# A change to a kernel

A Trainium2 kernel in raw Bass. Each change is traced through the code before it is run; then its result is given, and at the end why.

## The inputs

From the reference program:

~~~python
D_MODEL = 2048
BATCH = 1
SEQ = 256
DEPTH = 2
MEM_LEN = 256
N_MIXERS = 2
HEAD_DIM = 128
MIX_WIDTH = D_MODEL
CROSS_HEADS = 4
CROSS_WIDTH = CROSS_HEADS * HEAD_DIM
TOK_WIDTH = MIX_WIDTH - CROSS_WIDTH
CONV_WIDTH = 3
DIFF_HEAD_DIM = 64
DIFF_HEADS = TOK_WIDTH // (2 * DIFF_HEAD_DIM)
IN_WIDTH = 3 * TOK_WIDTH + CROSS_WIDTH + MIX_WIDTH
ROPE_THETA = 10000.0
RMS_EPS = 1e-6
Q_BLOCK = 128
NEG_BIG = -1e30
N_CONV_LAYERS = (DEPTH + 1) // 2
N_DIFF_LAYERS = DEPTH // 2
kernel_name = "hybrid_shortconv_diffattn_memxattn"
_drawn_inputs = setup_inputs
def setup_inputs(seed: int = 0) -> dict:
    key = jax.random.key(seed)
    ks = jax.random.split(key, 14)
    f32 = jnp.float32
    x = jax.random.normal(ks[0], (BATCH, SEQ, D_MODEL), f32)
    mem = jax.random.normal(ks[1], (BATCH, MEM_LEN, D_MODEL), f32)
    offsets = jax.random.randint(ks[2], (BATCH, 1), 0, 1024, dtype=jnp.int32)
    positions = offsets + jnp.arange(SEQ, dtype=jnp.int32)[None, :]
    pre_norm = 1.0 + 0.05 * jax.random.normal(ks[3], (DEPTH, D_MODEL), f32)
    post_norm = 1.0 + 0.05 * jax.random.normal(ks[4], (DEPTH, D_MODEL), f32)
    mem_norm = 1.0 + 0.05 * jax.random.normal(ks[5], (DEPTH, D_MODEL), f32)
    w_in = jax.random.normal(ks[6], (DEPTH, D_MODEL, IN_WIDTH), f32) * D_MODEL ** -0.5
    w_kv_mem = jax.random.normal(ks[7], (DEPTH, D_MODEL, 2 * CROSS_WIDTH), f32) * D_MODEL ** -0.5
    w_out = jax.random.normal(ks[8], (DEPTH, MIX_WIDTH, D_MODEL), f32) * MIX_WIDTH ** -0.5
    conv_w = jax.random.normal(ks[9], (N_CONV_LAYERS, TOK_WIDTH, CONV_WIDTH), f32) * CONV_WIDTH ** -0.5
    diff_lambda = 0.1 * jax.random.normal(ks[10], (N_DIFF_LAYERS, 4, DIFF_HEAD_DIM), f32)
    diff_subln = 1.0 + 0.05 * jax.random.normal(ks[11], (N_DIFF_LAYERS, 2 * DIFF_HEAD_DIM), f32)
    return {"x": x, "mem": mem, "positions": positions, "pre_norm": pre_norm,
            "post_norm": post_norm, "mem_norm": mem_norm, "w_in": w_in,
            "w_kv_mem": w_kv_mem, "w_out": w_out, "conv_w": conv_w,
            "diff_lambda": diff_lambda, "diff_subln": diff_subln}
def setup_inputs(seed=0):
    import zlib
    import numpy as np
    out = dict(_drawn_inputs(seed))
    spreads = {}
    factors = {'mem_norm': 8.0, 'diff_lambda': 4.473, 'diff_subln': 8.0}
    for name, (base, spread) in spreads.items():
        noise = np.random.default_rng([zlib.crc32(name.encode()), seed]).standard_normal(out[name].shape)
        drawn = base * np.exp(spread * noise) if base else spread * noise
        out[name] = __import__('jax').numpy.asarray(drawn.astype(out[name].dtype))
    for name, factor in factors.items():
        out[name] = (out[name] * factor).astype(out[name].dtype)
    return out
~~~

## The kernel

This version passes the check below. Parts that the changes do not touch are left out, as marked.

~~~python
import math
import numpy as np
import concourse.bass as bass
from concourse import mybir
D_MODEL, SEQ, MEM_LEN, DEPTH = 2048, 256, 256, 2
HEAD_DIM, CROSS_HEADS, DIFF_DIM, CONV_WIDTH = 128, 4, 64, 3
CROSS_WIDTH = CROSS_HEADS * HEAD_DIM
TOK_WIDTH = D_MODEL - CROSS_WIDTH
ROPE_THETA, RMS_EPS, NEG_BIG = 10000.0, 1e-6, -1e30
P = 128
KT = D_MODEL // P
TT = SEQ // P
BCOLS = 256
ACOLS = 512
UNIT = 1024
SLOTS = 4
B_UNITS = KT * BCOLS // UNIT
A_UNITS = KT * ACOLS // UNIT
B_KT = KT // B_UNITS
K_KT = UNIT // CROSS_WIDTH
A_KT = KT // A_UNITS
PAIRS = TOK_WIDTH // BCOLS
QM_COL = 3 * TOK_WIDTH
GATE_COL = QM_COL + CROSS_WIDTH
XGATE_COL = GATE_COL + TOK_WIDTH
OUT0_ORDER = [0, 2, 4, 6, 12, 14, 8, 10]
# ... lines 27 to 33 stand in the diff
PI_BELOW = 3.1415925
G_KM0, U_KM0 = 0, 0
G_VM0, U_VM0 = 2, 8
G_QM0, U_QM0 = 3, 16
G_XG0, U_XG0 = 5, 24
# ... lines 39 to 53 left out
    def __init__(self, eng, sem, base=0):
        self.eng, self.sem, self.base, self.n = eng, sem, base, 0
# ... lines 56 to 62 left out
def build(nc, x_in, mem_in, positions, pre_norm, post_norm, mem_norm, w_in, w_kv_mem, w_out,
# ... lines 64 to 73 left out
    XB = sb("memT_split", [P, KT, 2 * MEM_LEN], f32r)
    L1 = nc.alloc_sbuf_tensor_at("layer1_area", [P, KT * 2 * MEM_LEN], f32, offset=xb_at).ap()
    xres = sb("x_residual", [P, TT, D_MODEL])
    s_at = -(-nc.sbuf_base // 32) * 32
    S = sb("stage_area", [P, 2 * D_MODEL])
# ... lines 79 to 82 left out
    kmT = sb("kmT", [P, CROSS_HEADS, MEM_LEN])
    vm = sb("vm", [P, MEM_LEN // P, CROSS_WIDTH])
    qmT_at = -(-nc.sbuf_base // 32) * 32
    qmT = sb("qmT", [P, CROSS_HEADS, SEQ])
    area = sb("layer0_area", [P, D_MODEL + 4])
    small = sb("small_terms", [P, 2, 256])
    xgate = sb("cross_gate0", [P, CROSS_HEADS, SEQ])
    ident = sb("ident", [P, P])
# ... lines 91 to 93 left out
    mem_rstd_row = sb("mem_rstd_row", [P, MEM_LEN])
    gT = sb("normT", [P, 2 * DEPTH * KT])
    cols = sb("columns", [P, 104])
    mem_raw = S.rearrange("p (t d) -> p t d", t=TT)
    y_all = S.rearrange("p (t d) -> p t d", t=TT)
    V = S[:, 0:TT * TOK_WIDTH].rearrange("p (t d) -> p t d", t=TT)
    tanh1 = S[:, 3072:3584].rearrange("p (c t) -> p c t", c=2)
    br1 = S[:, 3584:4096].rearrange("p (c t) -> p c t", c=2)
# ... lines 102 to 109 stand in the diff
    vm_hi, vm_lo = ([f[:, 1024 * i:1024 * (i + 1)].rearrange("p (m e) -> p m e", m=MEM_LEN // P) for f in free]
                    for i in range(2))
    kmT_lo = sb_at("kmT_lo", [P, CROSS_HEADS, MEM_LEN], kmT_at)
    qmT_lo = sb_at("qmT_lo", [P, CROSS_HEADS, SEQ], qmT_at)
    crossT1 = L1[:, 7168:8192].rearrange("p (h t) -> p h t", h=CROSS_HEADS)
    def l1(at):
        return L1[:, at:at + 512]
    qT, qrot, kT, krot = l1(0), l1(512), l1(1024), l1(1536)
    sgate = [l1(2048).rearrange("p (c t) -> p c t", c=2), l1(2560).rearrange("p (c t) -> p c t", c=2)]
    prob = L1[:, 3072:4608].rearrange("p (h m k) -> p h m k", h=2, m=2)
    probT = L1[:, 4608:5376].rearrange("p (h k) -> p h k", h=2)
    prob_blocks = prob[:, :, 1, :]
    QUADRANTS = [(a, b) for a in range(4) for b in range(4)]
# ... lines 123 to 126 left out
    sq_junk = gpost.rearrange("p (t d) -> p t d", t=TT)
    xin = area[:, 0:512].rearrange("p (c t) -> p c t", c=2)
    val0 = area[:, 512:1024].rearrange("p (c t) -> p c t", c=2)
    def rows(a):
        return a.rearrange("p (t c) -> p t c", t=TT)
    def in_rows(a):
        return a.rearrange("p (c t) -> p t c", t=TT)
    xres_flat = xres.rearrange("p t d -> p (t d)")
    tap_slots = [xres_flat[:, 1536 * i:1536 * (i + 1)] for i in range(2)]
    x_rows, tanh_rows = rows(xres_flat[:, 3072:4096]), rows(area[:, 0:1024])
    u_rows, u_before, u_part, b_rows = (rows(S[:, 1024 * i:1024 * (i + 1)]) for i in range(4))
# ... lines 138 to 144 left out
    mem_rstd, x_rstd, y_rstd, both_rstd = cols[:, 4:6], cols[:, 6:8], cols[:, 8:10], cols[:, 4:8]
# ... lines 146 to 153 left out
    ps = nc.alloc_psum_tensor("psum", [P, 8, 512], f32).ap()
    def banks(s):
        return ps[:, 2 * s:2 * s + 2, :]
    score = ps[:, 4:8, :].rearrange("p (m b) c -> p m b c", b=2)
    score1 = score[:, :, 0, :].rearrange("p m (h k) -> p m h k", h=2)
    score0 = score[:, :, 1, 0:256].rearrange("p m (h k) -> p m h k", h=2)
    def sem(name):
        return nc.alloc_semaphore(name)
# ... lines 162 to 167 left out
    x_loaded, misc_loaded = [sem(f"x_loaded{i}") for i in range(TT)], sem("misc_loaded")
    x_again = sem("x_loaded_again")
    mem_rows_loaded, pre_rows_loaded = sem("mem_norm_loaded"), sem("pre_norm_loaded")
    unit_begun = [sem(f"unit{n}_first_half") for n in range(2)]
# ... lines 172 to 177 stand in the diff
    y_squared, y_taken = sem("y_squared"), sem("y_taken")
    ident_step, const_ready = sem("ident_step"), sem("const_ready")
    tr_done, tr_hi, tr_lo = sem("tr_done"), sem("tr_hi"), sem("tr_lo")
# ... lines 181 to 186 left out
    km_ready = sem("km_ready")
    xkeys_hi, xqueries_hi, xkeys_lo, xqueries_lo = (sem("xkeys_hi"), sem("xqueries_hi"), sem("xkeys_lo"),
                                                    sem("xqueries_lo"))
# ... lines 190 to 196 stand in the diff
    rope_done, s_done, max_ready, exp_done = sem("rope_done"), sem("score_done"), sem("max_ready"), sem("exp_done")
    w_ready, blocks_turned, wt_ready = sem("weights_ready"), sem("weight_blocks_turned"), sem("weightsT_ready")
# ... lines 199 to 206 left out
    def _(sp):
        def unit(u, slot, dst, src):
            if not isinstance(u, int) or u >= SLOTS:
                sp.wait_ge(lo_ready, u - SLOTS + 1)
            sp.dma_start(dst, src).then_inc(raw_loaded[slot], 16)
        def column_group(u, w, col, at={}):
            w = w.rearrange("(k p) n -> p k n", p=P)
            for n in range(B_UNITS):
                if n in at:
                    at[n]()
                unit(u + n, n % SLOTS, raw[:, n % SLOTS, :].rearrange("p (k c) -> p k c", k=B_KT),
                     w[:, B_KT * n:B_KT * (n + 1), bass.ds(col, BCOLS)])
        def row_group(u, w, col, order):
            w = w.rearrange("(k p) n -> p k n", p=P)
            for n, k in enumerate(order):
                unit(u + n, n % SLOTS, raw[:, n % SLOTS, :].rearrange("p (k c) -> p k c", k=A_KT),
                     w[:, k:k + A_KT, col:col + ACOLS])
# ... lines 224 to 226 left out
        def load_mem(i):
            part = slice(2 * P * i, 2 * P * (i + 1))
            sp.dma_start(mem_raw[:, :, part], mem_v[:, :, part]).then_inc(mem_loaded[i], 16)
        def load_x(t):
            sp.dma_start(xres[:, t, :], x_v[:, t, :]).then_inc(x_loaded[t], 16)
        def load_rest():
            sp.dma_start(cols[:, 0:2], rope_consts).then_inc(misc_loaded, 16)
            sp.dma_start(subg_raw, diff_subln[0].rearrange("(p a) -> p a", a=1)).then_inc(misc_loaded, 16)
        def first_keys(w):
            w = w.rearrange("(k p) n -> p k n", p=P)[:, :, 0:CROSS_WIDTH]
            for n in range(2):
                load_mem(n)
                sp.dma_start(raw[:, n, 0:CROSS_WIDTH], w[:, 2 * n, :]).then_inc(unit_begun[n], 16)
                sp.dma_start(raw[:, n, CROSS_WIDTH:], w[:, 2 * n + 1, :]).then_inc(raw_loaded[n], 16)
# ... lines 241 to 259 left out
        def shift_tokens(j):
            sp.wait_ge(bank_free, G_MIX + 4 * j + 2)
            for first, last in ((0, 112), (112, P - 1)):
                sp.dma_start(u_before[first + 1:last + 1, :, :], u_rows[first:last, :, :]).then_inc(u_shifted, 16)
# ... lines 264 to 268 left out
        for g in range(4):
            row_group(U_OUT0 + A_UNITS * g, w_out[0], ACOLS * g, OUT0_ORDER)
        memory(1, U_KM1)
        for i in range(2):
            column_group(U_QM1 + B_UNITS * i, w_in[1], QM_COL + BCOLS * i)
        for g in range(3):
            row_group(U_V + A_UNITS * g, w_in[1], 2 * TOK_WIDTH + ACOLS * g, in_order)
        def swap_halves(G, src, dst, loaded):
            sp.wait_ge(bank_free, G + 1)
            for b in range(4):
                o = 32 * (b ^ 1)
                sp.dma_start(dst[32 * b:32 * b + 32, :], src[o:o + 32, :]).then_inc(loaded, 16)
        def pair(p, first=False):
            for g, col in enumerate((0, TOK_WIDTH, GATE_COL)):
                column_group(p * (3 * B_UNITS) + (U_PAIR + B_UNITS * g), w_in[1], p * BCOLS + col)
                if g == 0 and not first:
                    swap_halves(p * 3 + (G_PAIR - 2), kT, krot, krot_loaded)
            swap_halves(p * 3 + G_PAIR, qT, qrot, qrot_loaded)
        pair(0, first=True)
        with sp.Fori(1, PAIRS) as p:
            pair(p)
        column_group(U_XG1, w_in[1], XGATE_COL)
        swap_halves(G_PAIR + 3 * PAIRS - 2, kT, krot, krot_loaded)
        column_group(U_XG1 + B_UNITS, w_in[1], XGATE_COL + BCOLS)
        for g in range(4):
            row_group(U_OUT1 + A_UNITS * g, w_out[1], ACOLS * g, OUT1_ORDER)
        out_v = out[0].rearrange("(p t) d -> p t d", p=P)
# ... lines 296 to 302 stand in the diff
        nc.gpsimd.memset(mask, 0.0).then_inc(ident_step, 1)
        nc.gpsimd.memset(ones, 1.0).then_inc(const_ready, 1)
        pool.wait_ge(ident_step, 2)
        nc.gpsimd.affine_select(out=ident, in_=ident, compare_op=ALU.not_equal, fill=1.0, base=0,
# ... lines 307 to 312 stand in the diff
        def first_bank_wait(G):
            if not isinstance(G, int) or G >= 2:
                pe.wait_ge(bank_free, G - 1)
        def column_group(G, u, s, X, x_steps=None, at={}):
            first_bank_wait(G)
            for n in range(B_UNITS):
                if n in at:
                    at[n]()
                if x_steps is not None:
                    pe.wait_ge(tr_lo, x_steps + 2 * (n + 1))
                pe.wait_ge(lo_ready, u + n + 1)
                hi = whi[:, n % SLOTS, :].rearrange("p (k c) -> p k c", k=B_KT)
                lo = wlo[:, n % SLOTS, :].rearrange("p (k c) -> p k c", k=B_KT)
                for k in range(B_KT):
                    kt = B_KT * n + k
                    for c in range(2):
                        o = banks(s)[:, c, :]
                        mm(o, hi[:, k, P * c:P * (c + 1)], X[:, kt, :], start=kt == 0, stop=False)
                        last = mm(o[:, SEQ:], lo[:, k, P * c:P * (c + 1)], X[:, kt, 0:SEQ],
                                  start=False, stop=kt == KT - 1)
                last.then_inc(unit_done, 1)
        def first_keys(X):
            def k_tile(n, k, tiles):
# ... lines 336 to 338 left out
                for c in tiles:
                    mm(ps[:, c, :], hi[:, P * c:P * (c + 1)], X[:, kt, :], start=kt == 0, stop=False)
# ... lines 341 to 363 left out
        def row_group(G, u, s, X, order, before=None, at={}, half_first=False):
# ... lines 365 to 368 left out
            for n, tiles in steps:
# ... lines 370 to 377 left out
                for k in range(A_KT):
                    for t in tiles:
# ... lines 380 to 383 left out
                        first, final = n == 0 and k == 0, n == len(order) - 1 and k == A_KT - 1
# ... lines 385 to 389 left out
                elif n == A_UNITS - 1:
                    last.then_inc(half_done, 1)
        def turn(n, src, ready=None):
# ... lines 393 to 398 left out
            for k in range(2):
                kt = 2 * (n % STEPS) + k
                for t in range(TT):
                    last = nc.tensor.transpose(ps[:, 4 + n % 4, 256 * k + P * t:256 * k + P * (t + 1)],
                                               src[:, t, P * kt:P * (kt + 1)], ident)
            last.then_inc(tr_done, 1)
        def cross_scores(l):
            pe.wait_ge(xkeys_lo, l + 1)
            pe.wait_ge(xqueries_lo, l + 1)
            for h in range(CROSS_HEADS):
                for t in range(TT):
                    o = ps[:, 4 + h, 256 * t:256 * (t + 1)]
                    q_hi, q_lo = (q[:, h, P * t:P * (t + 1)] for q in (qmT_hi[l], qmT_lo))
                    mm(o, q_lo, kmT_hi[l][:, h, :], start=True, stop=False)
# ... lines 413 to 426 stand in the diff
            for h in range(CROSS_HEADS):
# ... lines 428 to 434 stand in the diff
            last.then_inc(xo_done, 1)
        in_order = list(range(0, KT, A_KT))
        pe.wait_ge(const_ready, 3)
        def idle_turns(n):
            for _ in range(n):
                nc.tensor.transpose(ps[:, 6, 0:P], ident, ident)
        idle_turns(10)
        pe.wait_ge(mem_rows_loaded, 16)
        nc.tensor.transpose(ps[:, 7, 0:32], mem_rows, ident[0:32, 0:32]).then_inc(norm_turned, 1)
# ... lines 444 to 448 left out
        def turns_of(first, steps, src, ready=None):
            def run():
                if ready:
                    ready()
                for n in steps:
                    turn(first + n, src)
            return run
# ... lines 456 to 458 left out
        def rows_turn():
# ... lines 460 to 462 left out
            nc.tensor.transpose(ps[:, 7, 256:288], pre_rows, ident[0:32, 0:32]).then_inc(norm_turned, 1)
            for t in range(TT):
                last = mm(ps[:, 7, P * t:P * (t + 1)], ones, diag[:, P * t:P * (t + 1)], start=True, stop=True)
# ... lines 466 to 470 left out
        row_group(G_VM0, U_VM0, 0, XB, in_order,
                  at={6: rows_turn, 7: turns_of(N_X, range(4), xres, x_ready)})
        column_group(G_QM0, U_QM0, 1, XA, x_steps=N_X, at={1: turns_of(N_X, range(4, 8), xres)})
        column_group(G_QM0 + 1, U_QM0 + B_UNITS, 0, XA)
        column_group(G_XG0, U_XG0, 1, XA)
# ... lines 476 to 482 stand in the diff
        def branch_turn(j):
            pe.wait_ge(b_ready, j + 1)
            pe.wait_ge(branch_ready, j + 1)
            for c in range(4):
                for t in range(TT):
                    last = nc.tensor.transpose(ps[:, 4 + c // 2, 256 * (c % 2) + P * t:256 * (c % 2) + P * (t + 1)],
                                               b_rows[:, t, P * c:P * (c + 1)], ident)
# ... lines 490 to 512 left out
        column_group(G_KM1 + 1, U_KM1 + B_UNITS, (G_KM1 + 1) % 2, XB)
        row_group(G_VM1, U_VM1, G_VM1 % 2, XB, in_order,
                  at={1: turns_of(N_H1, range(4), y_all, lambda: pe.wait_ge(xs_ready, 4)),
                      4: turns_of(N_H1, range(4, 8), y_all)})
        column_group(G_QM1, U_QM1, G_QM1 % 2, XA, x_steps=N_H1)
        column_group(G_QM1 + 1, U_QM1 + B_UNITS, (G_QM1 + 1) % 2, XA)
        for g in range(3):
            row_group(G_V + g, U_V + A_UNITS * g, (G_V + g) % 2, XA, in_order)
# ... lines 521 to 529 stand in the diff
            for h in range(2):
                o = ps[:, 6, 256 * h:256 * (h + 1)]
                v = [V[:, t, bass.ds(p * (2 * P) + P * h, P)] for t in range(TT)]
                mm(o[:, 0:P], probT[:, h, 0:P], v[0], start=True, stop=True)
                mm(o[:, P:], probT[:, h, P:2 * P], v[0], start=True, stop=False)
                last = mm(o[:, P:], probT[:, h, 2 * P:], v[1], start=False, stop=True)
            last.then_inc(pv_done, 1)
        def diff_out_turn(p, exps=None):
            pe.wait_ge(on_ready, p + 1)
            if exps is not None:
                pe.wait_ge(exp_done, exps)
            for g in range(4):
                last = nc.tensor.transpose(ps[:, 7, P * g:P * (g + 1)], o_sb[:, g, :], ident)
            last.then_inc(n_done, 1)
        def diff_scores(p, first=False):
            pe.wait_ge(rope_done, p * 2 + 2)
            if not first:
                pe.wait_ge(o_taken, p)
            for h in range(2):
                for t in range(TT):
# ... lines 550 to 554 left out
        def pair(p, s, first=False, second=False):
            G, u = p * 3 + G_PAIR, p * (3 * B_UNITS) + U_PAIR
            in_query, in_keys, in_gate = {}, {}, {}
            if not first:
                in_query[1] = lambda: diff_scores(p - 1, second)
                in_gate[1] = lambda: diff_values(p - 1)
            if not first and not second:
                in_keys[3] = lambda: diff_out_turn(p - 2, p * 8)
            column_group(G, u, s, XA, at=in_query)
            column_group(G + 1, u + B_UNITS, 1 - s, XA, at=in_keys)
            column_group(G + 2, u + 2 * B_UNITS, s, XA, at=in_gate)
        pair(0, G_PAIR % 2, first=True)
        pe.wait_ge(xo_taken, 1)
        pair(1, (G_PAIR + 1) % 2, second=True)
        with pe.Fori(2, PAIRS, 2) as p:
            pair(p, G_PAIR % 2)
            pair(p + 1, (G_PAIR + 1) % 2)
        column_group(G_XG1, U_XG1, G_XG1 % 2, XA,
# ... lines 573 to 586 stand in the diff
        run = nc.scalar.activation
        act.dma_start(mem_rows, mem_norm.rearrange("l (k p) -> (l k) p", p=P)).then_inc(mem_rows_loaded, 16)
        act.dma_start(pre_rows, pre_norm.rearrange("l (k p) -> (l k) p", p=P)).then_inc(pre_rows_loaded, 16)
        act.wait_ge(const_ready, 1)
        run(cols[:, 94:95], ones[:, 0:1], ACT.Copy)
        def high(u, n, n0=0):
            for i in range(n0, n):
# ... lines 594 to 597 left out
                run(whi[:, slot, :], raw[:, slot, :], ACT.Copy).then_inc(hi_ready, 1)
        def take_small(G, u, s):
            act.wait_ge(unit_done, u + B_UNITS)
            if not isinstance(G, int) or G >= 1:
                act.wait_ge(bank_free, G)
            run(small, banks(s)[:, :, SEQ:], ACT.Copy).then_inc(small_copied, 1)
# ... lines 604 to 608 left out
        def column_group(G, u, s, at={}):
            ahead(u, B_UNITS, at)
            take_small(G, u, s)
        def row_group(G, u, s, outs, scale=None, at={}):
# ... lines 613 to 615 left out
            if scale is None:
                run(outs, banks(s), ACT.Copy).then_inc(bank_free, 1)
            else:
                run(outs[:, 0, :], banks(s)[:, 0, :], ACT.Copy, scale=scale[:, 0:1])
                run(outs[:, 1, :], banks(s)[:, 1, :], ACT.Copy, scale=scale[:, 1:2]).then_inc(bank_free, 1)
        def out_group(i, u, s, at={}):
# ... lines 622 to 639 left out
        def begin_roots():
            act.wait_ge(const_ready, 3)
            run(root_begun, ident[:, 0:1], ACT.Sqrt)
        def squares(src, junk, dst, done):
            run(junk, src, ACT.Square, accum_out=dst).then_inc(done, 1)
        def turned(n, X, g0):
            act.wait_ge(tr_done, n + 1)
            for k in range(2):
                kt = 2 * (n % STEPS) + k
                dst, src = X[:, kt, 0:256], ps[:, 4 + n % 4, 256 * k:256 * (k + 1)]
                if n >= N_H1:
                    dst, src = in_rows(dst), src.rearrange("p (t c) -> p t c", t=TT)
                last = run(dst, src, ACT.Copy, scale=gT[:, g0 + kt:g0 + kt + 1])
            last.then_inc(tr_hi, 1)
        def keep(n):
            act.wait_ge(tr_lo, n + 1)
            run(memT[:, 2 * n:2 * n + 2, :], ps[:, 4 + n % 4, :].rearrange("p (k t) -> p k t", k=2), ACT.Copy)\
                .then_inc(kept_even, 1)
        def scaled_again(steps):
            for n in steps:
                act.wait_ge(kept_odd if n % 2 else kept_even, n // 2 + 1)
                for kt in (2 * n, 2 * n + 1):
                    last = run(XB[:, kt, 0:256], memT[:, kt, :], ACT.Copy, scale=gT[:, 3 * KT + kt:3 * KT + kt + 1])
                last.then_inc(mem1_hi, 1)
        def cross_exp(l):
            act.wait_ge(xmax_ready, l + 1)
# ... lines 666 to 675 stand in the diff
        def cross_queries_high(l):
            act.wait_ge(bank_free, (G_QM0, G_QM1)[l] + 2)
            run(qmT_hi[l], qmT, ACT.Copy).then_inc(xqueries_hi, 1)
        def cross_vm_high(l):
            act.wait_ge(xs_done, l + 1)
            act.wait_ge(bank_free, (G_VM0, G_VM1)[l] + 1)
            run(vm_hi[l], vm, ACT.Copy).then_inc(vm_hi_ready, 1)
        def steps_of(first, steps, X, g0):
            return lambda: [turned(first + n, X, g0) for n in steps]
        def half_squares(src, half, t, column, done):
            part = slice(half * (D_MODEL // 2), (half + 1) * (D_MODEL // 2))
            at = 4 * half + column
            run(sq_junk[:, t, :], src[:, t, part], ACT.Square, accum_out=half_ss[:, at:at + 1]).then_inc(done, 1)
# ... lines 689 to 695 left out
        def first_high(n, half):
            act.wait_ge(raw_loaded[n] if half else unit_begun[n], 16)
            part = slice(CROSS_WIDTH * half, CROSS_WIDTH * (half + 1))
            run(whi[:, n, part], raw[:, n, part], ACT.Copy).then_inc(hi_ready if half else hi_begun, 1)
# ... lines 700 to 718 left out
        def take_keys(i):
# ... lines 720 to 722 left out
            run(small, banks(i)[:, :, SEQ:], ACT.Copy).then_inc(small_copied, 1)
# ... lines 724 to 733 left out
        row_group(G_VM0, U_VM0, 0, vm, scale=mem_rstd, at={6: steps_of(N_X, range(4), XA, 0)})
        column_group(G_QM0, U_QM0, 1, at={0: steps_of(N_X, range(4, 8), XA, 0)})
        act.wait_ge(tr_lo, N_X + STEPS)
        def load_taps(j):
            taps = conv_w[0:1, ACOLS * j:ACOLS * (j + 1), :].rearrange("l c k -> l (c k)")
# ... lines 739 to 742 left out
        column_group(G_QM0 + 1, U_QM0 + B_UNITS, 0, at={2: lambda: cross_keys_high(0)})
        scaled_again(range(4, 8))
        def tanh_of(G, src, dst):
            act.wait_ge(bank_free, G + 1)
            run(dst, src, ACT.Tanh, scale=0.5).then_inc(tanh_done, 1)
# ... lines 748 to 754 stand in the diff
            act.wait_ge(b_turned, j + 1)
            run(XC[:, 4 * j:4 * j + 4, 0:SEQ], ps[:, 4:6, :].rearrange("p b (h t) -> p (b h) t", h=2), ACT.Copy)\
# ... lines 757 to 760 left out
        for j in range(MIXES):
            for g in range(4):
# ... lines 763 to 767 left out
                if g == 3:
                    act.wait_ge(unit_done, u + A_UNITS)
                    act.wait_ge(bank_free, G)
                    run(tanh_rows, banks(G % 2), ACT.Tanh, scale=0.5).then_inc(tanh_done, 1)
        act.wait_ge(bank_free, G_OUT0)
        act.dma_start(gpost, post_norm[0:1, :].partition_broadcast(P)[:, 0, :]).then_inc(gpost_loaded, 16)
        def load_x_again(n):
            def run():
                t, part = n // 2, slice(n % 2 * (D_MODEL // 2), (n % 2 + 1) * (D_MODEL // 2))
                act.dma_start(xres[:, t, part], x_in[0].rearrange("(p t) d -> p t d", p=P)[:, t, part])\
                   .then_inc(x_again, 16)
            return run
# ... lines 780 to 785 left out
        for t in range(TT):
            act.wait_ge(x_new, t + 1)
            squares(xres[:, t, :], y_all[:, t, :], ss[:, 2 + t:3 + t], x_squared)
        act.dma_start(gpost, post_norm[1:2, :].partition_broadcast(P)[:, 0, :]).then_inc(gpost_loaded, 16)
        column_group(G_KM1 + 1, U_KM1 + B_UNITS, (G_KM1 + 1) % 2)
        row_group(G_VM1, U_VM1, G_VM1 % 2, vm, scale=mem_rstd,
# ... lines 792 to 797 left out
        column_group(G_QM1 + 1, U_QM1 + B_UNITS, (G_QM1 + 1) % 2, at={1: lambda: cross_keys_high(1)})
        def tables():
            act.wait_ge(angle_ready, 1)
            run(cosT, cosT, ACT.Sin)
            run(sinT, sinT, ACT.Sin)
# ... lines 803 to 809 stand in the diff
                cross_take(1)
        def move_weights(p, first, last):
            act.wait_ge(blocks_turned, p + 1)
            for a, b in QUADRANTS[first:last]:
                to = probT.rearrange("p h (k a r) -> p h k a r", k=3, a=4)[32 * b:32 * b + 32, :, :, a, :]
                block = prob_blocks.rearrange("p h (k b r) -> p h k b r", k=3, b=4)[32 * a:32 * a + 32, :, :, b, :]
                run(to, block, ACT.Copy).then_inc(wt_ready, 1)
        def take_values(p):
            act.wait_ge(pv_done, p + 1)
            o = ps[:, 6, :].rearrange("p (g e) -> p g e", g=4)
            run(o_sb, o, ACT.Copy).then_inc(o_copied, 1)
            for g in range(4):
                run(o_sq[:, g, :], o[:, g, :], ACT.Square, accum_out=ss[:, 4 + g:5 + g]).then_inc(o_copied, 1)
        def exps(p):
            act.wait_ge(max_ready, p + 1)
            for m in range(2):
                for h in range(2):
                    for t in range(TT):
                        i = 4 * m + 2 * h + t
                        run(prob[:, h, m, P * t:P * (1 + 2 * t)], (score0 if t == 0 else score1)[:, m, h, :],
                            ACT.Exp, bias=xnegmax[:, i:i + 1], scale=D_SCALE,
                            accum_out=xsum[:, i:i + 1]).then_inc(exp_done, 1)
        def pair(p, s, first=False):
            G, u = p * 3 + G_PAIR, p * (3 * B_UNITS) + U_PAIR
            column_group(G, u, s, at={} if first else {2: lambda: exps(p - 1)})
            column_group(G + 1, u + B_UNITS, 1 - s,
                         at={} if first else {1: lambda: move_weights(p - 1, 0, 8), 2: lambda: move_weights(p - 1, 8, 16)})
            column_group(G + 2, u + 2 * B_UNITS, s, at={} if first else {1: lambda: take_values(p - 1)})
            tanh_of(G + 2, val1, tanh1)
        pair(0, G_PAIR % 2, first=True)
        with act.Fori(1, PAIRS - 1, 2) as p:
            pair(p, (G_PAIR + 1) % 2)
            pair(p + 1, G_PAIR % 2)
        pair(PAIRS - 1, (G_PAIR + 1) % 2)
        column_group(G_XG1, U_XG1, G_XG1 % 2, at={2: lambda: exps(PAIRS - 1)})
        tanh_of(G_XG1, val1, tanh1)
        column_group(G_XG1 + 1, U_XG1 + B_UNITS, (G_XG1 + 1) % 2,
                     at={1: lambda: move_weights(PAIRS - 1, 0, 8), 2: lambda: move_weights(PAIRS - 1, 8, 16)})
        tanh_of(G_XG1 + 1, val1, tanh1)
# ... lines 849 to 854 stand in the diff
        MULT, ADD, SUB, MAX, MIN = ALU.mult, ALU.add, ALU.subtract, ALU.max, ALU.min
        def low(u, n, n0=0):
# ... lines 857 to 861 left out
        def combine(G, columns, u, s, dst):
            dve.wait_ge(lo_ready, u + (SLOTS + B_UNITS))
            dve.wait_ge(small_copied, columns + 1)
            V_.tensor_tensor(dst, banks(s)[:, :, 0:SEQ], small, ADD).then_inc(bank_free, 1)
        def ahead(u, n, at, first=0):
            for i in range(first, n):
# ... lines 868 to 870 left out
        def column_group(G, columns, u, s, dst, at={}):
            ahead(u, B_UNITS, at)
            combine(G, columns, u, s, dst)
        def row_group(u, at={}, first=0):
            ahead(u, min(A_UNITS, UNITS - (u + SLOTS)), at, first)
        def turned(n, X, g0):
            dve.wait_ge(tr_hi, n + 1)
            for k in range(2):
                kt = 2 * (n % STEPS) + k
                hi_x, lo_x, src = X[:, kt, 0:256], X[:, kt, 256:512], ps[:, 4 + n % 4, 256 * k:256 * (k + 1)]
# ... lines 881 to 892 left out
        def rsqrt(st, dst, total, count, eps=None, between=None):
# ... lines 894 to 913 left out
        def split_branch(st, src, k, in_order=False):
# ... lines 915 to 922 left out
        st = Steps(dve, dve_step)
        dve.wait_ge(norm_turned, 1)
        V_.tensor_copy(gT[:, 2 * KT:4 * KT], ps[:, 7, 0:32]).then_inc(norm_ready, 1)
# ... lines 926 to 928 left out
        def op(ins):
            st.did(ins)
            st.need()
# ... lines 932 to 937 left out
        def first_low(n, half):
            dve.wait_ge(hi_ready if half else hi_begun, n + 1)
            part = slice(CROSS_WIDTH * half, CROSS_WIDTH * (half + 1))
# ... lines 941 to 971 left out
        def combine_keys(i, lows):
            dve.wait_ge(lo_ready, lows)
            dve.wait_ge(small_copied, i + 1)
            V_.tensor_tensor(kmT[:, 2 * i:2 * i + 2, :], banks(i)[:, :, 0:SEQ], small, ADD).then_inc(bank_free, 1)
# ... lines 976 to 985 left out
        def take_row():
            dve.wait_ge(norm_turned, 2)
            dve.wait_ge(row_done, 1)
            V_.tensor_copy(gT[:, 0:2 * KT], ps[:, 7, 256:288]).then_inc(norm_ready, 1)
            V_.tensor_copy(mem_rstd_row, ps[:, 7, 0:256]).then_inc(row_copied, 1)
        def scale_x(dst):
            for t in range(TT):
                V_.tensor_scalar(dst[:, t, :], xres[:, t, :], x_rstd[:, t:t + 1], None, MULT).then_inc(xs_ready, 1)
        def scale_h1():
            dve.wait_ge(x_squared, 4 + TT)
            rsqrt(st, x_rstd, ss[:, 2:4], D_MODEL)
            st.need()
            scale_x(y_all)
        def first_tokens():
            row_diagonals()
            scale_x(xres)
        row_group(U_VM0, first=2, at={2: first_tokens, 4: take_row, 6: steps_of(N_X, range(4), XA, 0)})
# ... lines 1003 to 1006 left out
        def low_part(lo, whole, hi, ready, l, done):
            dve.wait_ge(ready, l + 1)
            V_.tensor_tensor(lo, whole, hi.bitcast(f32), SUB).then_inc(done, 1)
        def cross_keys_low(l):
            low_part(kmT_lo, kmT, kmT_hi[l], xkeys_hi, l, xkeys_lo)
        def cross_queries_low(l):
            low_part(qmT_lo, qmT, qmT_hi[l], xqueries_hi, l, xqueries_lo)
# ... lines 1014 to 1021 stand in the diff
        op(V_.tensor_scalar(subg, subg_raw, 0.5 * (1.0 - LAMBDA_INIT), None, MULT))
        def silu_twice(tanhs, tanh, gate, dst):
            dve.wait_ge(tanh_done, tanhs)
            return V_.scalar_tensor_tensor(dst, tanh, 1.0, gate, ADD, MULT)
        def cross_max(l):
            dve.wait_ge(xs_done, l + 1)
            op(V_.tensor_reduce(xmax, ps[:, 4:8, :].rearrange("p h (t k) -> p (h t) k", t=2), AX, MAX))
            V_.tensor_scalar(xnegmax, xmax, -X_SCALE, None, MULT).then_inc(xmax_ready, 1)
        def cross_normalise(l):
            dve.wait_ge(xexp_done, 8 * (l + 1))
            op(V_.reciprocal(xrcp, xsum))
            for g in range(8):
                last = V_.tensor_scalar(xprob[l][:, g, :], xprob[l][:, g, :], xrcp[:, g:g + 1], None, MULT)
# ... lines 1035 to 1040 stand in the diff
        cross_normalise(0)
        column_group(G_XG0 + 1, 5, U_XG0 + B_UNITS, 0, val0, at={3: lambda: cross_vm_low(0)})
        op(silu_twice(2, xin, val0, xgate[:, 2:4, :]))
        cross_weights_low(0)
        cross_o = ps[:, 4:6, :].rearrange("p b (h t) -> p (b h) t", h=2)
        def first_cross_branch():
            dve.wait_ge(xo_done, 1)
            op(V_.scalar_tensor_tensor(xg_flat, ps[:, 4:6, :].rearrange("p b c -> p (b c)"), 0.5, xg_flat, MULT, MULT))
# ... lines 1049 to 1056 left out
        def taps(j, k):
            return tap(j, k).unsqueeze(1).broadcast_to([P, TT, ACOLS])
# ... lines 1059 to 1073 left out
        for j in range(MIXES):
# ... lines 1075 to 1089 left out
            V_.scalar_tensor_tensor(b_rows, tanh_rows, 1.0, banks((G + 3) % 2), ADD, MULT).then_inc(bank_free, 1)
            dve.wait_ge(bank_free, G + 4)
            V_.scalar_tensor_tensor(b_rows, b_rows, 0.5, u_rows, MULT, MULT).then_inc(b_ready, 1)
        def out_group(i, u, s, at={}):
# ... lines 1094 to 1097 left out
            part = slice(ACOLS * g, ACOLS * (g + 1))
            V_.tensor_tensor(y_all[:, 1, part], banks(s)[:, 1, :], gpost[:, part], MULT).then_inc(y_taken, 1)
            dve.wait_ge(y_squared, 2 * i + 1)
            V_.tensor_tensor(y_all[:, 0, part], banks(s)[:, 0, :], gpost[:, part], MULT).then_inc(bank_free, 1)
# ... lines 1102 to 1120 left out
        row_group(U_VM1, at={1: steps_of(N_H1, range(4), XA, KT), 4: steps_of(N_H1, range(4, 8), XA, KT)})
# ... lines 1122 to 1124 left out
        row_group(U_V, at={3: lambda: cross_queries_low(1)})
# ... lines 1126 to 1151 left out
        dve.wait_ge(xo_done, 2)
        V_.tensor_copy(crossT1, cross_o).then_inc(xo_taken, 1)
# ... lines 1154 to 1159 left out
        def rope(st, loaded, loads, t, rot):
# ... lines 1161 to 1164 left out
            V_.tensor_tensor(t, t, rot, ADD).then_inc(rope_done, 1)
# ... lines 1166 to 1171 left out
        def out_take(st, p, parity):
            dve.wait_ge(n_done, p + 1)
            V_.scalar_tensor_tensor(br1, two(ps[:, 7, :]), subg, sgate[parity], MULT, MULT).then_inc(o_taken, 1)
            dve.wait_ge(o_taken, p + 2)
            split_branch(st, br1, bass.ds(p * 2, 2), in_order=True)
        def softmax_max(st, p):
            dve.wait_ge(s_done, p + 1)
            for sc in (score0, score1[:, :, :, P:]):
                st.did(V_.tensor_tensor(sc, sc, mask4, ADD))
            st.need()
            mx = xmax.rearrange("p (m h t) -> p m h t", m=2, h=2)
            st.did(V_.tensor_reduce(mx[:, :, :, 0], score0, AX, MAX))
            st.did(V_.tensor_reduce(mx[:, :, :, 1], score1, AX, MAX))
            st.need()
            V_.tensor_scalar(xnegmax, xmax, -D_SCALE, None, MULT).then_inc(max_ready, 1)
        def softmax_weights(st, p, parity):
            dve.wait_ge(exp_done, p * 8 + 8)
            sum0, rcp1 = xsum[:, 0:4], xrcp[:, 4:8]
            st.did(V_.reciprocal(rcp1, xsum[:, 4:8]))
            st.did(V_.scalar_tensor_tensor(o_eps[parity], sum0, RMS_EPS, sum0, MULT, MULT))
            st.need()
            st.did(V_.scalar_tensor_tensor(rcp1, rcp1, neg_lam, sum0, MULT, MULT))
            st.need()
            for h in range(2):
                for t in range(TT):
                    seg = slice(P * t, P * (1 + 2 * t))
                    last = V_.scalar_tensor_tensor(prob[:, h, 0, seg], prob[:, h, 1, seg],
                                                   rcp1[:, 2 * h + t:2 * h + t + 1], prob[:, h, 0, seg],
                                                   MULT, ADD)
            last.then_inc(w_ready, 1)
            dve.wait_ge(w_ready, p + 1)
            V_.transpose(prob_blocks, prob[:, :, 0, :]).then_inc(blocks_turned, 1)
        def pair(st, p, s, parity, first=False, second=False):
# ... lines 1205 to 1210 left out
            if not first:
                in_query[1] = lambda: softmax_max(st, p - 1)
                in_query[2] = lambda: softmax_weights(st, p - 1, 1 - parity)
            if not first and not second:
                in_query[3] = lambda: out_norm(st, p - 2, parity)
                in_gate[1] = lambda: out_take(st, p - 2, parity)
            column_group(G, c, u, s, two(qT), at=in_query)
            column_group(G + 1, c + 1, u + B_UNITS, 1 - s, two(kT))
            column_group(G + 2, c + 2, u + 2 * B_UNITS, s, val1, at=in_gate)
            dve.wait_ge(bank_free, G + 3)
            st.did(silu_twice(p + (MIXES + 3), tanh1, val1, sgate[parity]))
        pair(st, 0, G_PAIR % 2, 0, first=True)
        pair(st, 1, (G_PAIR + 1) % 2, 1, second=True)
        before_pairs, TWO_PAIR_STEPS = st.base + st.n, 2 * (4 + 12 + 1 + 8)
        with dve.Fori(2, PAIRS, 2) as p:
# ... lines 1226 to 1229 left out
        st = Steps(dve, dve_step, before_pairs + (PAIRS - 2) * (TWO_PAIR_STEPS // 2))
        def cross_branch(i, tanhs):
            G = G_XG1 + i
            dve.wait_ge(bank_free, G + 1)
            op(silu_twice(tanhs, tanh1, val1, val1))
            op(V_.scalar_tensor_tensor(val1, val1, 0.5, crossT1[:, 2 * i:2 * i + 2, :], MULT, MULT))
# ... lines 1236 to 1242 stand in the diff
        cross_branch(1, MIXES + PAIRS + 4)
# ... lines 1244 to 1250 stand in the diff
            op(V_.tensor_reduce(y_half, y_ss.rearrange("p (t g) -> p t g", t=TT)[:, :, 0:3], AX, ADD))
            V_.tensor_scalar(y_part, y_half, 1.0 / D_MODEL, RMS_EPS, MULT, ADD).then_inc(part_ready, 1)
        row_group(U_OUT1 + 3 * A_UNITS, at={2: y_known})
        part, last_banks = slice(3 * ACOLS, 4 * ACOLS), banks((G_OUT1 + 3) % 2)
        def y_minus_half(t):
            dve.wait_ge(y_squared, 15 + t)
            op(V_.tensor_scalar(rs_v[:, t:t + 1], y_ss[:, 4 * t + 3:4 * t + 4], 1.0 / D_MODEL, y_part[:, t:t + 1],
                                MULT, ADD))
            st.did(V_.tensor_scalar(y_half[:, t:t + 1], rs_v[:, t:t + 1], -0.5, None, MULT))
        def y_rstd_of(t):
            y, half, about = y_rstd[:, t:t + 1], y_half[:, t:t + 1], rs_t[:, t:t + 1]
# ... lines 1262 to 1268 stand in the diff
                                    xres[:, t, cols_], MULT, ADD).then_inc(out_ready, 1)
        dve.wait_ge(bank_free, G_OUT1 + 3)
        dve.wait_ge(part_ready, 1)
        for t in range(TT):
# ... lines 1273 to 1275 left out
            op(V_.tensor_tensor(y_all[:, t, part], last_banks[:, t, :], gpost[:, part], MULT))
            y_rstd_of(t)
            for store in STORES:
# ... lines 1279 to 1303 left out
~~~

## The check

Each version is built for the chip and then run in the instruction-level simulator with its race detector on. The run must end, and the outputs must be finite and agree with the reference within bounds. A version can fail by a data race, a semaphore race, a deadlock, NaN or inf, wrong values, a read of memory that it has not written, or a refusal by the build. The simulator fills memory that was never written with NaN and refuses most reads of bytes that still belong to an earlier tile. The race detector takes semaphore waits and drains, with what follows from them, as order. Queue order serves between TensorE's matmuls and transposes, except in the row-tile case below; on another engine it does not order a compute instruction's write after an earlier compute instruction's read, whatever the distance. It also counts as data races, when nothing orders them, two engines on one PSUM bank and 32-partition quadrant, reads included; two matmuls from different row tiles of one tiling mode into one bank and quadrant; and two Pool instructions in which different Q7 cores both read or both write the same 16 partitions, the cores being counted from each operand's start partition. A wait on an engine's compute instruction covers its earlier compute instructions. Most reads of SBUF or PSUM bytes last written under another tensor's name are refused, padding included.

## Change 1, to the kernel above

~~~diff
--- before.py
+++ after.py
@@ -27,7 +27,7 @@
 OUT1_ORDER = [0, 2, 4, 6, 12, 14, 8, 10]
 MIXES = TOK_WIDTH // ACOLS
 MIX_COLS = (0, 2 * TOK_WIDTH, TOK_WIDTH, QM_COL + CROSS_WIDTH)
-STORES = [(0, 0, 1024), (0, 1024, 2048)] + [(1, ACOLS * g, ACOLS * (g + 1)) for g in range(4)]
+STORES = [(0, 0, 1024), (0, 1024, 2048)] + [(1, ACOLS * g, ACOLS * (g + 1)) for g in range(1, 4)]
 LAMBDA_INIT = 0.8 - 0.6 * math.exp(-0.3 * 1)
 TWO_PI = (6.28125, 2029 / 2 ** 20, 2 * math.pi - 6.28125 - 2029 / 2 ** 20)
 ROUND = 1.5 * 2.0 ** 23
@@ -102,8 +102,10 @@
     xprob = [a[:, 0:2048].rearrange("p (h k) -> p h k", h=2 * CROSS_HEADS) for a in (S, L1)]
     def sb_at(name, shape, at, dt=f32r):
         return nc.alloc_sbuf_tensor_at(name, shape, dt, offset=at).ap()
-    xprobT_hi, xprobT_lo = ([sb_at(f"xprobT_{part}{l}", [P, CROSS_HEADS, 2 * MEM_LEN], at + first)
+    xprobT_hi, xprobT_lo = ([sb_at(f"xprobT_{part}{l}", [P, 4, 512], at + first)
                              for l, at in enumerate((s_at, xb_at))] for part, first in (("hi", 4 * 2048), ("lo", 0)))
+    xprobT = [a[:, 0:2048].rearrange("p (a c) -> p a c", a=4) for a in (S, L1)]
+    xblocks = [a[:, 2048:4096] for a in (S, L1)]
     free = [XC[:, 12:16, :].rearrange("p k c -> p (k c)"), sb_at("cross_hi1", [P, 2048], xb_at + 4 * 4096)]
     kmT_hi, qmT_hi = ([f[:, 1024 * i:1024 * (i + 1)].rearrange("p (h t) -> p h t", h=CROSS_HEADS) for f in free]
                       for i in range(2))
@@ -172,6 +174,7 @@
     hi_begun, lo_begun = sem("first_hi_halves"), sem("first_lo_halves")
     keys_half, tile_turned = sem("first_keys_half_done"), sem("first_tiles_turned")
     gpost_loaded, out_stored = sem("gpost_loaded"), sem("out_stored")
+    rstd_known, first_scaled, first_added = sem("last_rstd_known"), sem("first_columns_scaled"), sem("first_columns_added")
     qrot_loaded, krot_loaded = sem("qrot_loaded"), sem("krot_loaded")
     late_loaded = sem("positions_lambda_loaded")
     mem_squared, x_squared, x_new = sem("mem_squared"), sem("x_squared"), sem("x_new")
@@ -190,7 +193,8 @@
     vm_hi_ready, vm_lo_ready, xpt_hi = sem("vm_hi_ready"), sem("vm_lo_ready"), sem("xprobT_hi_ready")
     xs_done, xmax_ready, xexp_done, xprob_ready = (sem("xscore_done"), sem("xmax_ready"),
                                                    sem("xexp_done"), sem("xprob_ready"))
-    xt_done, xpt_ready, xo_done, xo_taken = sem("xturn_done"), sem("xprobT_ready"), sem("xout_done"), sem("xout_taken")
+    xblocks_turned, xblocks_moved = sem("xprob_blocks_turned"), sem("xprob_blocks_moved")
+    xpt_ready, xo_done, xo_taken = sem("xprobT_ready"), sem("xout_done"), sem("xout_taken")
     tanh_done, branch_ready = sem("tanh_done"), sem("branch_ready")
     u_shifted, taps_loaded = sem("u_shifted"), [sem(f"conv_taps_loaded{j}") for j in range(MIXES)]
     b_ready, b_turned, b_hi = sem("branch_rows_ready"), sem("branch_rows_turned"), sem("branch_hi")
@@ -296,7 +300,7 @@
         for n, (t, lo_col, hi_col) in enumerate(STORES):
             sp.wait_ge(out_ready, n + 1)
             sp.dma_start(out_v[:, t, lo_col:hi_col], xres[:, t, lo_col:hi_col]).then_inc(out_stored, 16)
-        sp.wait_ge(out_stored, 16 * len(STORES))
+        sp.wait_ge(out_stored, 16 * (len(STORES) + 1))
     @block.gpsimd
     def _(pool):
         nc.gpsimd.memset(ident, 0.0).then_inc(ident_step, 1)
@@ -307,6 +311,9 @@
                                 pattern=[[-1, P]], channel_multiplier=1).then_inc(const_ready, 1)
         nc.gpsimd.affine_select(out=mask, in_=mask, compare_op=ALU.is_ge, fill=NEG_BIG, base=0,
                                 pattern=[[-1, P]], channel_multiplier=1).then_inc(const_ready, 1)
+        pool.wait_ge(first_scaled, 1)
+        nc.gpsimd.tensor_tensor(xres[:, 1, 0:ACOLS], y_all[:, 1, 0:ACOLS], xres[:, 1, 0:ACOLS], ALU.add)\
+          .then_inc(first_added, 1)
     @block.tensor
     def _(pe):
         mm = nc.tensor.matmul
@@ -413,14 +420,6 @@
                     mm(o, q_hi, kmT_lo[:, h, :], start=False, stop=False)
                     last = mm(o, q_hi, kmT_hi[l][:, h, :], start=False, stop=True)
             last.then_inc(xs_done, 1)
-        def cross_turn(l):
-            pe.wait_ge(xprob_ready, l + 1)
-            for h in range(CROSS_HEADS):
-                for m in range(MEM_LEN // P):
-                    for t in range(TT):
-                        last = nc.tensor.transpose(ps[:, 4 + h, 256 * m + P * t:256 * m + P * (t + 1)],
-                                                   xprob[l][:, 2 * h + t, P * m:P * (m + 1)], ident)
-                last.then_inc(xt_done, 1)
         def cross_values(l):
             pe.wait_ge(vm_lo_ready, l + 1)
             pe.wait_ge(xpt_ready, 4 * (l + 1))
@@ -428,7 +427,8 @@
                 o = ps[:, 4 + h // 2, 256 * (h % 2):256 * (h % 2) + 256]
                 for m in range(MEM_LEN // P):
                     v_hi, v_lo = (v[l][:, m, P * h:P * (h + 1)] for v in (vm_hi, vm_lo))
-                    p_hi, p_lo = (p[l][:, h, 256 * m:256 * (m + 1)] for p in (xprobT_hi, xprobT_lo))
+                    p_hi, p_lo = (p[l].rearrange("p a (h t m r) -> p h m t a r", h=CROSS_HEADS, t=TT, m=2)[:, h, m]
+                                  for p in (xprobT_hi, xprobT_lo))
                     mm(o, v_lo, p_hi, start=m == 0, stop=False)
                     mm(o, v_hi, p_lo, start=False, stop=False)
                     last = mm(o, v_hi, p_hi, start=False, stop=m == 1)
@@ -476,7 +476,6 @@
         pe.wait_ge(bank_free, G_QM0 + 2)
         cross_scores(0)
         column_group(G_XG0 + 1, U_XG0 + B_UNITS, 0, XA)
-        cross_turn(0)
         def first_cross_values():
             pe.wait_ge(bank_free, G_VM0 + 1)
             cross_values(0)
@@ -521,9 +520,7 @@
             if g == 0:
                 pe.wait_ge(bank_free, G_QM1 + 2)
                 cross_scores(1)
-            elif g == 1:
-                cross_turn(1)
-            else:
+            elif g == 2:
                 cross_values(1)
         def diff_values(p):
             pe.wait_ge(wt_ready, p * 16 + 16)
@@ -573,14 +570,16 @@
                      at={1: lambda: diff_scores(PAIRS - 1)})
         column_group(G_XG1 + 1, U_XG1 + B_UNITS, (G_XG1 + 1) % 2, XA)
         done0 = MIXES + 1
+        def last_values():
+            diff_out_turn(PAIRS - 2, PAIRS * 8)
+            diff_values(PAIRS - 1)
         for g in range(4):
             if g >= 2:
                 y_wait(4 + g - 2)
             row_group(G_OUT1 + g, U_OUT1 + A_UNITS * g, (G_OUT1 + g) % 2, XC, OUT1_ORDER,
                       before=branch_wait({0: done0 + PAIRS - 2, 4: done0 + PAIRS - 1, 5: done0 + PAIRS,
                                           6: done0 + PAIRS + 1, 7: done0 + PAIRS + 2}),
-                      at={0: lambda: diff_out_turn(PAIRS - 2, PAIRS * 8), 1: lambda: diff_values(PAIRS - 1),
-                          5: lambda: diff_out_turn(PAIRS - 1)} if g == 0 else {},
+                      at={2: last_values, 6: lambda: diff_out_turn(PAIRS - 1)} if g == 0 else {},
                       half_first=g == 3)
     @block.scalar
     def _(act):
@@ -666,10 +665,15 @@
             for g in range(2 * CROSS_HEADS):
                 run(xprob[l][:, g, :], ps[:, 4 + g // 2, 256 * (g % 2):256 * (g % 2) + 256], ACT.Exp,
                     bias=xnegmax[:, g:g + 1], scale=X_SCALE, accum_out=xsum[:, g:g + 1]).then_inc(xexp_done, 1)
+        def cross_move(l):
+            act.wait_ge(xblocks_turned, 4 * (l + 1))
+            for a, b in QUADRANTS:
+                act.dma_start(xprobT[l][32 * b:32 * b + 32, a, :], xblocks[l][32 * a:32 * a + 32, 512 * b:512 * (b + 1)])\
+                   .then_inc(xblocks_moved, 16)
         def cross_take(l):
-            for h in range(CROSS_HEADS):
-                act.wait_ge(xt_done, 4 * l + h + 1)
-                run(xprobT_hi[l][:, h, :], ps[:, 4 + h, :], ACT.Copy).then_inc(xpt_hi, 1)
+            act.wait_ge(xblocks_moved, 256 * (l + 1))
+            for a in range(4):
+                run(xprobT_hi[l][:, a, :], xprobT[l][:, a, :], ACT.Copy).then_inc(xpt_hi, 1)
         def cross_keys_high(l):
             act.wait_ge(km_ready, l + 1)
             run(kmT_hi[l], kmT, ACT.Copy).then_inc(xkeys_hi, 1)
@@ -748,7 +752,7 @@
         column_group(G_XG0, U_XG0, 1, at={0: lambda: cross_queries_high(0)})
         tanh_of(G_XG0, val0, xin)
         cross_exp(0)
-        column_group(G_XG0 + 1, U_XG0 + B_UNITS, 0, at={2: lambda: cross_vm_high(0)})
+        column_group(G_XG0 + 1, U_XG0 + B_UNITS, 0, at={2: lambda: cross_vm_high(0), 3: lambda: cross_move(0)})
         tanh_of(G_XG0 + 1, val0, xin)
         cross_take(0)
         def branch_high(j):
@@ -803,7 +807,7 @@
             run(lam_exp, lam_dot, ACT.Exp).then_inc(table_ready, 1)
         for g in range(3):
             row_group(G_V + g, U_V + A_UNITS * g, (G_V + g) % 2, V[:, :, ACOLS * g:ACOLS * (g + 1)],
-                      at=({2: lambda: cross_queries_high(1)}, {3: lambda: cross_vm_high(1)}, {2: tables})[g])
+                      at=({2: lambda: cross_queries_high(1)}, {3: lambda: cross_vm_high(1), 4: lambda: cross_move(1)}, {2: tables})[g])
             if g == 0:
                 cross_exp(1)
             elif g == 1:
@@ -849,6 +853,11 @@
         for g in range(4):
             out_group(4 + g, U_OUT1 + A_UNITS * g, (G_OUT1 + g) % 2,
                       at={1: begin_roots} if g == 1 else {1: lambda: take_values(PAIRS - 1)} if g == 0 else {})
+        act.wait_ge(rstd_known, 2)
+        run(y_all[:, 1, 0:ACOLS], y_all[:, 1, 0:ACOLS], ACT.Copy, scale=y_rstd[:, 1:2]).then_inc(first_scaled, 1)
+        act.wait_ge(first_added, 1)
+        act.dma_start(out[0].rearrange("(p t) d -> p t d", p=P)[:, 1, 0:ACOLS], xres[:, 1, 0:ACOLS])\
+           .then_inc(out_stored, 16)
     @block.vector
     def _(dve):
         V_ = nc.vector
@@ -1014,8 +1023,8 @@
         def cross_vm_low(l):
             low_part(vm_lo[l], vm, vm_hi[l], vm_hi_ready, l, vm_lo_ready)
         def cross_weights_low(l):
-            for h in range(CROSS_HEADS):
-                low_part(xprobT_lo[l][:, h, :], ps[:, 4 + h, :], xprobT_hi[l][:, h, :], xpt_hi, 4 * l + h, xpt_ready)
+            for a in range(4):
+                low_part(xprobT_lo[l][:, a, :], xprobT[l][:, a, :], xprobT_hi[l][:, a, :], xpt_hi, 4 * l + a, xpt_ready)
         column_group(G_QM0 + 1, 3, U_QM0 + B_UNITS, 0, qmT[:, 2:4, :], at={3: lambda: cross_keys_low(0)})
         scaled_again(range(4, 8))
         dve.wait_ge(misc_loaded, 16 * 2)
@@ -1035,6 +1044,11 @@
                 if g < 7:
                     st.did(last)
             last.then_inc(xprob_ready, 1)
+            dve.wait_ge(xprob_ready, l + 1)
+            for h in range(CROSS_HEADS):
+                blocks = xblocks[l].rearrange("p (b h c r) -> p h c b r", b=4, h=CROSS_HEADS, c=4)[:, h]
+                V_.transpose(blocks, xprob[l][:, 2 * h:2 * h + 2, :].rearrange("p t (m b r) -> p (t m) b r", m=2, b=4))\
+                  .then_inc(xblocks_turned, 1)
         column_group(G_XG0, 4, U_XG0, 1, val0, at={0: lambda: cross_queries_low(0)})
         op(silu_twice(1, xin, val0, xgate[:, 0:2, :]))
         cross_max(0)
@@ -1236,7 +1250,7 @@
             split_branch(st, val1, slice(12 + 2 * i, 14 + 2 * i), in_order=True)
         columns = columns_before(G_XG1, 21)
         column_group(G_XG1, columns, U_XG1, G_XG1 % 2, val1,
-                     at={1: lambda: softmax_max(st, PAIRS - 1), 2: lambda: softmax_weights(st, PAIRS - 1, 1)})
+                     at={0: lambda: softmax_max(st, PAIRS - 1), 2: lambda: softmax_weights(st, PAIRS - 1, 1)})
         cross_branch(0, MIXES + PAIRS + 3)
         column_group(G_XG1 + 1, columns + 1, U_XG1 + B_UNITS, (G_XG1 + 1) % 2, val1,
                      at={2: lambda: out_norm(st, PAIRS - 2, 0)})
@@ -1244,7 +1258,7 @@
         for g in range(3):
             out_group(4 + g, U_OUT1 + A_UNITS * g, (G_OUT1 + g) % 2,
                       at={1: lambda: out_take(st, PAIRS - 2, 0), 2: lambda: out_norm(st, PAIRS - 1, 1),
-                          5: lambda: out_take(st, PAIRS - 1, 1)}
+                          4: lambda: out_take(st, PAIRS - 1, 1)}
                       if g == 0 else {})
         def y_known():
             dve.wait_ge(y_squared, 14)
@@ -1262,7 +1276,8 @@
             dve.wait_ge(root_ready, t + 1)
             op(V_.reciprocal(y, y_root[:, t:t + 1]))
             op(V_.scalar_tensor_tensor(about, y, y, half, MULT, MULT))
-            op(V_.scalar_tensor_tensor(y, about, 1.5, y, ADD, MULT))
+            V_.scalar_tensor_tensor(y, about, 1.5, y, ADD, MULT).then_inc(rstd_known, 1)
+            dve.wait_ge(rstd_known, t + 1)
         def finish(t, lo_col, hi_col):
             cols_ = slice(lo_col, hi_col)
             V_.scalar_tensor_tensor(xres[:, t, cols_], y_all[:, t, cols_], y_rstd[:, t:t + 1],
~~~

### Trace

1. The diff in order.
- `STORES` loses (1, 0, 512), leaving five entries.
- `xprobT_hi/lo` become [P, 4, 512], the same 8192 bytes each. New views: `xprobT` (columns 0:2048 of S or L1) and `xblocks` (2048:4096).
- New semaphores: `rstd_known`, `first_scaled`, `first_added`, `xblocks_turned`, `xblocks_moved`. `xt_done` is removed.
- SP: final wait is 16 * 6.
- Pool: one add on `xres[:, 1, 0:512]`.
- PE: `cross_turn` and both calls removed; `cross_values` reads permuted moving operands; OUT1 hooks move to 2 and 6.
- ACT: `cross_move` (16 DMAs), new `cross_take`, tail scale and store.
- DVE: `cross_weights_low` by `a`; four transposes in `cross_normalise`; `softmax_max` at 0; `out_take` at 4; `rstd_known` replaces one `op`.

2. Byte map. `xprobT_lo` starts at byte 0, so it covers floats 0:2048, the bytes of `xprob` and `xprobT`. `xprobT_hi` starts at byte 8192, so it covers floats 2048:4096, the bytes of `xblocks`. No allocation grows. Is any byte read under a stale name? DVE writes `xblocks` and the DMAs read it, both as S/L1. The DMAs write `xprobT` as S/L1; ACT and DVE read it so. PE reads hi and lo only after they are written under their own names. When low part `a` is written over its own source, parts `a+1` onward still belong to S/L1. Closed.

3. Index map. For head h the transpose input is [p, (t m), b, r] with shape [4, 4, 32]; the output [p, c, b, r] has steps 32, 512, 1 and base 128h. Both have 512 elements per partition. A 32x32 block turn puts query row 32a+i, key 128m+32b+r at partition 32a+r, column 512b+128h+32(2t+m)+i. The DMA for (a, b) takes partitions 32a.., columns 512b.. to partitions 32b.., row a. So partition 32b+r, row a, column 128h+64t+32m+i holds the weight of query column 128t+32a+i. For a=1, b=2, h=3, t=1, m=0, i=5, r=7: source partition 39, column 1477; destination partition 71, row 1, column 453; query column 165, key 71. Correct.

4. `"p a (h t m r) -> p h m t a r"` at [h, m] gives [P, 2, 4, 32], steps 64, 512, 1, walked in order t, a, r: query columns 0..255. That matches the 256 output columns, and partition p is key 128m+p, as `v[l][:, m, ...]` expects. Three free steps plus the partition fit the 4-D operand described by the Trainium skill's SBUF page. The producers still write f32r tiles through ACT and DVE.

5. Order around the transposes. `last.then_inc(xprob_ready, 1)` followed by `dve.wait_ge(xprob_ready, l + 1)` covers all eight scalings. Could `xblocks` overwrite live data? In layer 0 these bytes held `mem_raw`; its PE transposes precede the `xs_done` that `cross_max` awaits. In layer 1 they held `XB`; PE runs VM1 before `cross_scores(1)`, and `cross_max(1)` waits `xs_done` 2. Closed by that wait, which covers earlier PE instructions.

6. The DMAs write over `xprob`. `act.wait_ge(xblocks_turned, 4 * (l + 1))` means all four transposes have read it. Destinations are 16 disjoint pieces (32 partitions by 512 columns). All sixteen share one semaphore; could a wait pass early? The DMA page of the Trainium skill warns of partial fills, but the wait is for the full total: 256, then 512, with layer 1 issued only after ACT passed 256. No partial fill reaches it.

7. `cross_take` writes hi over `xblocks` after that wait, so the sources have been read. ACT reads `xprobT[a]` before `xpt_hi` 4l+a+1; DVE overwrites the same piece after waiting for exactly that value in `low_part`. `xpt_ready` reaches 4 and 8, as PE waits. DVE's low write is elementwise in place with equal patterns. Closed.

8. With `cross_turn` gone, who keeps PE off banks 4 and 5 while the scores are read? `cross_values` waits `xpt_ready`, which follows the moves, the transposes and every `xexp_done`. For banks 6 and 7 in layer 1, `pe.wait_ge(xo_taken, 1)` stands before pair 1. Intervening printed groups use banks 0 to 3. Closed.

9. Deadlock in layer 0? ACT runs `cross_exp(0)`, then XG0+1 with `cross_move(0)` at 3. DVE runs `cross_normalise(0)` before its XG0+1 group, needing only those exponentials. No cycle. In layer 1, ACT waits at V group 1, hook 4, after `cross_exp(1)`. The position of DVE's `cross_normalise(1)` is in left-out lines; nothing printed forms a cycle.

10. `softmax_max` at hook 0 of XG1 waits `s_done` 6. PE issues `diff_scores(5)` at its n=1, needing unit u only. DVE is four units ahead, so `lo_ready` is already u+4. The original hook 1 already depended on finished ropes, and no hook 0 held one, so the rope is before this group. ACT's `exps(5)` at 2 then gets `max_ready`. No cycle.

11. OUT1 group 0. PE reaches hook 2 after units u and u+1, available before the group. It turns output 4 (`n_done` 5), then issues `diff_values(5)` (`pv_done` 6). DVE hook 1 waits the former, ACT hook 1 the latter; neither withholds units u..u+3. `take_values(5)` overwrites `o_sb` after `pv_done`, covering the turn of output 4.

12. DVE hook 4 waits `n_done` 6, from PE hook 6. By then DVE has converted i=0..3, giving `lo_ready` u+8; PE n=4 and n=5 need u+6 at most. Branch waits for n=4, 5, 6 are 9, 10, 11, met by the two cross branches and `out_take(4)`. n=7 needs 12, from the `out_take(5)` just released. Bank 7: `on_ready` 6 comes from `out_norm(5)` at DVE hook 2, after `out_take(4)` read it. The different hook numbers close safely.

13. V bytes: the late `diff_values(5)` reads S columns 1280:1536 and 2816:3072. Group 0's `y_all` writes are S 0:512 and 2048:2560, and occur after its matmuls. Closed.

14. Tail. DVE increments `rstd_known` once per t and waits t+1, so `finish` sees `y_rstd`. ACT waits 2, covering DVE's writes of `y_all[:, 1, 0:512]` and its earlier reads of `xres`. ACT scales in place; Pool waits `first_scaled`, which also covers ACT's old squares of `xres`, and adds in SBUF with fp32, legal on Pool. ACT waits `first_added` before its DMA. DVE's `finish` for t=1 touches columns from 512 up, and its last product writes 1536:2048: disjoint. The result is y*rstd+x, unchanged apart from rounding.

15. Completion: SP stores five pieces, ACT one; 6*16=96 equals `16 * (len(STORES) + 1)`. `out_ready` is consumed five times under the shortened list. The missing piece (1, 0, 512) is exactly the ACT store.

16. Weighing. No printed line yields a fault. The riskiest new access is the sixteen DMAs writing over `xprob`, closed by `act.wait_ge(xblocks_turned, 4 * (l + 1))`; the residual risk is the left-out position of the layer 1 normalisation. The forecast is a pass.

Verdict before the run: it passes the check (chance of passing: 82 in 100).

### Result

The version passed the check.

## Why change 1 passed

A near version deadlocked:

~~~text
DeadlockException: Deadlock detected!
simulate(): machine quiescent with 56 timeline(s) still parked — deadlock:
  core 0 I-1499: parked on SemWait { wait: SyncWait { sync_type: semaphore, id: 174, ant_name: Some("xprobT_ready"), wait_mode: sem_ge_imm, wait_value: Some(4), wait_reg: None }, receive_overhead_ns: 29 }
  core 0 I-1516: parked on Dev
~~~

From that version to this one:

~~~diff
--- before.py
+++ after.py
@@ -572,6 +572,6 @@
         done0 = MIXES + 1
         def last_values():
+            diff_out_turn(PAIRS - 2, PAIRS * 8)
             diff_values(PAIRS - 1)
-            diff_out_turn(PAIRS - 2, PAIRS * 8)
         for g in range(4):
             if g >= 2:
@@ -753,5 +753,5 @@
         tanh_of(G_XG0, val0, xin)
         cross_exp(0)
-        column_group(G_XG0 + 1, U_XG0 + B_UNITS, 0, at={2: lambda: cross_vm_high(0)})
+        column_group(G_XG0 + 1, U_XG0 + B_UNITS, 0, at={2: lambda: cross_vm_high(0), 3: lambda: cross_move(0)})
         tanh_of(G_XG0 + 1, val0, xin)
         cross_take(0)
@@ -808,5 +808,5 @@
         for g in range(3):
             row_group(G_V + g, U_V + A_UNITS * g, (G_V + g) % 2, V[:, :, ACOLS * g:ACOLS * (g + 1)],
-                      at=({2: lambda: cross_queries_high(1)}, {3: lambda: cross_vm_high(1)}, {2: tables})[g])
+                      at=({2: lambda: cross_queries_high(1)}, {3: lambda: cross_vm_high(1), 4: lambda: cross_move(1)}, {2: tables})[g])
             if g == 0:
                 cross_exp(1)
~~~

The change breaks most easily in the new hand-off of the turned weights. `cross_take(l)` no longer waits for a PE turn. It waits for `xblocks_moved` at `256 * (l + 1)`, and only the DMAs of `cross_move(l)` raise that semaphore: sixteen at 16 each, so 256 a layer.

The passing version calls it twice, with `3: lambda: cross_move(0)` in group `G_XG0 + 1` and `4: lambda: cross_move(1)` in V group 1. Each call comes before the matching `cross_take`.

The near version has the wait but lacks both calls. It also differs in `last_values`, where `diff_values(PAIRS - 1)` stood before `diff_out_turn(PAIRS - 2, PAIRS * 8)`. That code comes much later on PE than `cross_values(0)`, so it cannot cause this stop, and the failed run does not test it. ACT would then stop in `cross_take(0)`, `xpt_hi` stays 0, `cross_weights_low(0)` cannot raise `xpt_ready`, and `cross_values(0)` waits for 4. The message shows the end of that chain: I-1499 parked on `xprobT_ready`, value 4. The printed part of the message does not show the ACT stop behind it, but the code does: nothing except `cross_move` raises `xblocks_moved`. The missing layer 1 call would leave the same gap, but that is not run, since layer 0 stops first.

The call in layer 0 is itself safe from a cycle. DVE runs `cross_normalise(0)`, with the four transposes, before its own `G_XG0 + 1` group, so `act.wait_ge(xblocks_turned, 4 * (l + 1))` can be met. The rule, that a wait needs reachable increments of its full count, comes from the code.

The trace in hindsight. The forecast was right. Steps 6, 7 and 9 decided it: the full count of 256, the chain from `xblocks_moved` through `xpt_hi` to `xpt_ready`, and the place of `cross_move(0)` before `cross_take(0)`. Step 3's worked element recounts correctly (column 1477 to row 1, column 453), as do step 12's branch counts and step 15's 96.



Step 9 rested on left-out lines for `cross_normalise(1)`, and step 10 inferred where the last rope stands. The pass settles for the simulator that neither place deadlocks. It settles nothing about a chip.

To carry over. When a change replaces an engine's turn by DMAs with a new semaphore, check that the function issuing them is called for every layer before the wait, and that the calls add up to the count waited for.
